# A change to a kernel

A Trainium2 kernel in raw Bass. Each change is traced through the code before it is run; then its result is given, and at the end why.

## The inputs

From the reference program:

~~~python
D_MODEL = 1024
BATCH = 1
SEQ = 256
DEPTH = 2
CTX_LEN = 256
GRID_W = 64
EPS = 1e-6
N_MOD = 9
D_FF = 2816
FNET_GROUPS = 4
FNET_GROUP_DIM = 128
FNET_DIM = FNET_GROUPS * FNET_GROUP_DIM
NA_HEADS = 8
NA_HEAD_DIM = 64
NA_DIM = NA_HEADS * NA_HEAD_DIM
NA_KH = 8
NA_KW = 16
AB_IN_DIM = FNET_DIM + 3 * NA_DIM
AB_OUT_DIM = FNET_DIM + NA_DIM
MLA_HEADS = 8
MLA_NOPE = 128
MLA_ROPE = 64
MLA_V = 128
MLA_Q_RANK = 384
MLA_KV_RANK = 128
MLA_IN_DIM = MLA_Q_RANK + MLA_KV_RANK + MLA_ROPE
ROPE_BASE = 10000.0
Q_BLOCK = 128
N_EVEN = (DEPTH + 1) // 2
N_ODD = DEPTH // 2
DEPTH_2 = 1
ATTN_GROUPS = ((128, 1), (512, 4), (2048, 16))
N_ATTN_GROUPS = 3
HEADS_PER_GROUP = 8
HEAD_DIM_A = 64
ATTN_GROUP_WIDTH = HEADS_PER_GROUP * HEAD_DIM_A
ATTN_QKV_WIDTH = N_ATTN_GROUPS * ATTN_GROUP_WIDTH
DN_HEADS = 8
DN_HEAD_DIM = 128
DN_WIDTH = DN_HEADS * DN_HEAD_DIM
CONV_WIDTH = 4
CHUNK = 64
N_EXPERT_GROUPS = 4
EXPERTS_PER_GROUP = 4
N_EXPERTS = N_EXPERT_GROUPS * EXPERTS_PER_GROUP
def setup_inputs(seed=0):
    out = dict(first_inputs(seed))
    for name, value in second_inputs(seed + 1).items():
        if name != "x":
            out[name + "_2"] = value
    return out
def setup_inputs(seed=0):
    import zlib
    import numpy as np
    out = dict(_drawn_inputs(seed))
    spreads = {}
    factors = {'norm_g': 3.672,
     'ab_rpb': 8.0,
     'mla_g_q': 8.0,
     'mla_g_kv': 8.0,
     'q_norm_2': 5.176,
     'k_norm_2': 8.0,
     'dn_out_norm_2': 2.88,
     'b_router_group_2': 5.364,
     'b_router_expert_2': 8.0,
     'norm_ple_2': 18.278}
    for name, (base, spread) in spreads.items():
        noise = np.random.default_rng([zlib.crc32(name.encode()), seed]).standard_normal(out[name].shape)
        drawn = base * np.exp(spread * noise) if base else spread * noise
        out[name] = __import__('jax').numpy.asarray(drawn.astype(out[name].dtype))
    for name, factor in factors.items():
        out[name] = (out[name] * factor).astype(out[name].dtype)
    return out
~~~

## The kernel

This version passes the check below. Parts that the changes do not touch are left out, as marked.

~~~python
from contextlib import ExitStack, contextmanager
import numpy as np
import concourse.bass as bass
from concourse import mybir
F32 = mybir.dt.float32
F32R = mybir.dt.float32r
ALU = mybir.AluOpType
ACT = mybir.ActivationFunctionType
AX = mybir.AxisListType
P = 128
D = 1024
KT = D // P
SEQ = 256
TOK = 2 * SEQ
QT = SEQ // P
N_MOD = 9
FF_TILES = 2816 // P
N_EXPERTS = 16
EXP_TILES = N_EXPERTS * 2
EPS = 1e-6
NEG = -1e30
# ... lines 22 to 34 stand in the diff
    ("up2", 44, UNIT, (11, 11, 11, 11)), ("down2", 24, UNIT, (2, 2, 2, 2)),
    ("mla_in", 5, UNIT, (2, 1, 1, 1)), ("mla_uq", 6, 6 * P, (3, 3, 3, 3)),
# ... lines 37 to 47 left out
SIZES = {name: n for name, _, n, _ in STREAM}
FIRST, COUNT, READS = {}, {}, {}
_u, _r = 0, (1, 1, 1, 1)
for _name, _n, _, _g in STREAM:
    FIRST[_name], COUNT[_name], READS[_name] = _u, _n, _r
# ... lines 53 to 64 stand in the diff
    ("norm_ple", KT), ("a_log", 8), ("dt_bias", 8), ("b_router", 20),
]
# ... lines 67 to 72 left out
    def __init__(self, sem, start=0):
        self.sem, self.base, self.k = sem, start, 0
# ... lines 75 to 85 left out
        for (t, per), s in zip(tallies, starts):
            t.base, t.k = i * per + s, 0
        yield i
        for t, per in tallies:
            assert t.k == per, (t.k, per)
    for (t, per), s in zip(tallies, starts):
        t.base, t.k = s + n * per, 0
# ... lines 93 to 95 left out
    half = (i[:, None] // 64 == i[None, :] // 64).astype(float)
    base = np.concatenate([eye, np.ones((P, P)), half], 1)
# ... lines 98 to 117 left out
    add = [np.where(o, 0.0, NEG) for o in ok]
    by_residue = n.reshape(P, 2).T.reshape(-1)
    add = [a[by_residue][:, by_residue] for a in add]
# ... lines 121 to 124 left out
    up = np.where(i[None, :] >= i[:, None], 0.0, NEG)
# ... lines 126 to 140 left out
def chunk_maker(inputs):
# ... lines 142 to 155 left out
        n, _, kt, _ = a.shape
        per = -(-kt // 8)
# ... lines 158 to 162 left out
    def pack(w, per):
        a = fm(w)
        n, _, kt, _ = a.shape
# ... lines 166 to 175 stand in the diff
    uq = f["mla_w_uq"][0].reshape(384, 8, 192)
    uq = np.concatenate([uq[:, :, :128].reshape(384, 1024), uq[:, :, 128:].reshape(384, 512)], 1)
# ... lines 178 to 184 stand in the diff
        "mla_o": units(f["mla_w_o"][0]),
        "b_qk": units(w_in[:, :3072]), "b_v": moving(w_in[:, 3072:4608]), "b_conv": units(w_in[:, 4608:7680]),
# ... lines 187 to 191 left out
    }
# ... lines 193 to 202 stand in the diff
    feat = lambda a: a.T.reshape(-1, P, a.shape[0]).transpose(1, 0, 2)
    rows = lambda v: np.broadcast_to(v.reshape(1, -1), (P, v.size))
    cond = np.stack([cols(f["c"][0]), cols(f["c_ctx"])], 2).reshape(P, -1)
# ... lines 206 to 228 left out
def build_program(nc, dram, out, last_phase="ple"):
    ctx = ExitStack()
    phases = PHASES[:PHASES.index(last_phase) + 1]
    with ctx:
        def sb(name, shape, dt=F32):
            return ctx.enter_context(nc.sbuf_tensor(name, shape, dt))
# ... lines 235 to 241 stand in the diff
        A = FF_TILES * TOK
# ... lines 243 to 247 left out
        base = sb("base", [P, 3 * P])
# ... lines 249 to 254 left out
        mods = sb("mods", [P, 2 * N_MOD * KT, 2])
        gains = sb("gains", [P, 6, KT, 2])
        cond = sb("cond", [P, KT, 2])
# ... lines 258 to 274 left out
        h_hi, h_lo = (view(h_all[:, j * H:(j + 1) * H], (KT, TOK)) for j in range(2))
# ... lines 276 to 279 left out
        def P_(name):
            a, b = PCOL[name]
            return par[:, a:b]
        lin = ctx.enter_context(nc.psum_tensor("lin", [P, 4, 512], F32))
# ... lines 284 to 289 stand in the diff
        inner_ready = sem("inner_ready")
        vec, act_own = sem("vector_step"), sem("scalar_step")
        made = {}
        def S(name):
            if name not in made:
                made[name] = sem(name)
            return made[name]
        A_U, A_Q, A_K, A_V = (j * 2048 for j in range(4))
        A_DFT, A_BIAS, A_FV, A_P, A_PT, A_OSB = 8192, 9472, 13568, 14592, 16128, 17664
        M_CQ, M_CKV, M_KR, M_QR = 0, 768, 1280, 1792
        M_CQH, M_CQL, M_CKH, M_CKL = 2816, 3584, 4352, 4864
        M_KRR, M_QRR, M_QN, M_KN, M_V, M_P, M_PT, M_ROPE, M_OSB = (
            5376, 5888, 6912, 8960, 13056, 17152, 18688, 20224, 20864)
        B_QK, B_V, B_BANDS, B_SC, B_P, B_PT, B_OSB = 0, 6144, 9216, 10240, 11776, 13312, 14848
        OA_HI, OA_LO = 20480, 21504
# ... lines 305 to 388 left out
        NORMS = {
            "ffn0": (0, TOK, "load"), "mixer_a": (1, TOK, "down0"), "ffn1": (2, TOK, "ab_out"),
            "ffn2": (3, TOK, "down1"), "mla": (4, TOK, "down2"), "ffn3": (5, SEQ, "mla_o"),
            "attn_b": (6, SEQ, "down3"), "moe": (7, SEQ, "b_out"), "ple": (8, SEQ, "exp_down"),
        }
        NORM_AFTER = {src: ph for ph, (_, _, src) in NORMS.items()}
# ... lines 395 to 410 left out
        def norm_shift(n, k, s):
# ... lines 412 to 421 stand in the diff
            view(small[:, 32:48], (2, 8)), view(small[:, 48:64], (2, 8)), view(small[:, 64:80], (2, 8)),
# ... lines 423 to 430 left out
        new_v, state, mixed = W(D_A, 16, P), W(D_T, 8, P), W(D_T + 1024, 8, P)
# ... lines 432 to 440 left out
        def scalar_delta(act, group_norm):
# ... lines 442 to 448 stand in the diff
                w = view(P_("conv_w"), (24, 4))
                w = w[:, 4 * i + j] if isinstance(i, int) else wide(w[:, bass.ds(i * 4 + j, 1)])
                act.wait_ge(units_done, i * 4 + FIRST["b_conv"] + j + 1)
                if not isinstance(i, int) or 4 * i + j >= 2:
                    act.wait_ge(S("conv_done"), i * 4 + j - 1)
                act.activation(gbuf[j % 2][:, 0:SEQ], lin[:, j, 0:SEQ], ACT.Copy, scale=w[:, 3:4]).then_inc(S("conv_first"), 1)
# ... lines 455 to 631 left out
        def vector_moe(dve, own, link):
# ... lines 633 to 668 left out
            for tt in range(2):
                ins = dve.tensor_tensor(combine[:, tt].rearrange("p (g e) -> p g e", g=4),
                                        r_hot[:, tt].unsqueeze(2).broadcast_to([P, 4, 4]),
                                        r_w[:, tt].unsqueeze(1).broadcast_to([P, 4, 4]), ALU.mult)
# ... lines 673 to 712 stand in the diff
            else:
# ... lines 714 to 725 stand in the diff
            "moe": ["exp_up", "exp_down"], "ple": ["ple_gate", "ple_w"],
        }
        @block.sync
        def _(sp):
# ... lines 730 to 736 stand in the diff
        def _(pool):
            for ph in phases:
                if ph == "mixer_a":
                    pool.wait_ge(lin_read[3], READS["down0 end"][3])
                    pool.dma_start(W(A_DFT, 1280), dram["c_dft"]).then_inc(S("dft_in"), 16)
                    pool.dma_start(W(A_BIAS, 4096), dram["bias"].rearrange("p a b c -> p (a b c)")).then_inc(S("bias_in"), 16)
# ... lines 743 to 757 left out
        def _(act):
# ... lines 759 to 762 left out
            def done_here(ins):
                act.wait_ge(act_own, own.inc(ins))
            def norm_root(ph):
                n, cols, src = NORMS[ph]
                for k in range(KT if src == "load" else KT - 1):
                    if src == "load":
# ... lines 769 to 779 stand in the diff
            def norm_high(ph):
                n, cols, _ = NORMS[ph]
# ... lines 782 to 800 left out
                        one(0, j)
# ... lines 802 to 824 stand in the diff
                items = group_norms(kind)
# ... lines 826 to 877 left out
            def high_part(groups, g, g0):
                _, (dv, hi, _) = groups[g]
                act.wait_ge(S("ot_full"), g0 + g + 1)
                act.activation(hi, out_tiles(dv), ACT.Copy).then_inc(S("ot_hi"), 1)
# ... lines 882 to 896 stand in the diff
                    for n in range(12):
                        act.wait_ge(units_done, FIRST["ab_uqk"] + n + 1)
                        act.activation(W(A_U, 12, TOK)[:, n], lin[:, n % 4], ACT.Copy,
                                       scale=NA_SCALE if n // 4 == 1 else 1.0).then_inc(lin_read[n % 4], 1)
                    for b in range(4):
                        act.wait_ge(units_done, FIRST["ab_v"] + 4)
# ... lines 903 to 957 left out
        def _(dve):
            own = Tally(vec)
            item, group = [0], [0]
# ... lines 961 to 976 stand in the diff
                    link(dve.tensor_copy(whi[s][:, 0:n], r[:, 0:n]))
                dve.tensor_tensor(wlo[s][:, 0:n], r[:, 0:n], whi[s][:, 0:n].bitcast(F32), ALU.subtract)\
                    .then_inc(weights_split, 1)
            def begin(stage):
                for j in range(LOOK):
                    split(stage, 0, j)
# ... lines 983 to 990 left out
            def through(stage, turn=None):
                bs, n = body(stage), COUNT[stage]
                whole, rest = divmod(n, bs)
                def one(i, j, last):
                    if last:
                        split_ahead(stage, i * bs + j)
                    else:
# ... lines 998 to 1005 stand in the diff
                else:
                    loops = 0
# ... lines 1008 to 1028 left out
            def norm(ph):
                n, cols, _ = NORMS[ph]
                if n:
                    norm_mean(ph)
                dve.wait_ge(S("rstd_rows"), n + 1)
                for t in range(KT + 1):
                    if t < KT:
                        for s in range(cols // SEQ):
                            c = slice(s * SEQ, (s + 1) * SEQ)
                            rows = rstd_rows[:, c]
                            if ph == "attn_b":
                                link(dve.scalar_tensor_tensor(x[:, t, c], x[:, t, c], P_("final_g")[:, t:t + 1], rows,
                                                              ALU.mult, ALU.mult))
                                rows = rstd_rows[:, SEQ:TOK]
                            ins = dve.scalar_tensor_tensor(W(0, KT, TOK)[:, t, c], x[:, t, c], norm_gain(ph, t, s), rows,
                                                           ALU.mult, ALU.mult)
                        ins.then_inc(S("h_scaled"), 1)
                    if t >= 1:
                        k = t - 1
                        dve.wait_ge(S("h_hi_ready"), 8 * n + k + 1)
                        for s in range(cols // SEQ):
                            c = slice(s * SEQ, (s + 1) * SEQ)
# ... lines 1051 to 1058 stand in the diff
                ins.then_inc(S("squares_added"), 1)
            def last_square(stage, cols):
                d = KT - 1
                for sq, gain in squares_for(NORM_AFTER[stage]):
# ... lines 1063 to 1065 left out
                        xs = sq[:, d, 0:cols]
                    ins = dve.tensor_tensor(sq[:, d, 0:cols], xs, xs, ALU.mult)
# ... lines 1068 to 1076 stand in the diff
                    row = combine_rows[:, bass.ds(i, 1), :].rearrange("p a t -> p (a t)") if not isinstance(i, int) \
                        else combine_rows[:, i]
                    link(dve.tensor_tensor(g, g, row, ALU.mult))
                dve.tensor_tensor(g, g, lin[:, j, 0:cols], ALU.mult).then_inc(lin_read[j], 1)
                dve.wait_ge(lin_read[j], i + READS[stage][j] + 1)
                hi, lo = (e_hi, e_lo) if experts else (a_hi, a_lo)
                at = lambda v: (v[:, t, 0:cols] if isinstance(t, int)
                                else v[:, bass.ds(t, 1), 0:cols].rearrange("p a t -> p (a t)"))
                link(dve.tensor_copy(at(hi), g))
                dve.tensor_tensor(at(lo), g, at(hi).bitcast(F32), ALU.subtract).then_inc(inner_ready, 1)
            def ffn_up(stage, cols):
                def ffn_turn(i, j):
                    if j % 2:
                        inner(stage, cols, i, j)
                def expert_turn(i, j):
                    ffn_turn(i, j)
                through(stage, expert_turn if stage == "exp_up" else ffn_turn)
            def add_to_x(stage, j_unit, d, scale_of, cols):
# ... lines 1095 to 1102 stand in the diff
                    xs = x[:, d, t]
# ... lines 1104 to 1169 left out
            def low_part(groups, g, g0):
                _, (dv, hi, lo) = groups[g]
                dve.wait_ge(S("ot_hi"), g0 + g + 1)
                dve.tensor_tensor(lo, out_tiles(dv), hi.bitcast(F32), ALU.subtract).then_inc(S("ot_done"), 1)
            dve.memset(zero[:, :], 0.0)
            link(dve.memset(eps[:, :], EPS))
            for b in range(4):
# ... lines 1177 to 1237 stand in the diff
                    norm(ph)
                    through("ab_uqk")
                    through("ab_v")
                    for b in range(4):
                        dve.wait_ge(lin_read[b], READS["ab_v end"][b])
# ... lines 1243 to 1301 left out
                if ph == "ple":
# ... lines 1303 to 1310 left out
                    for n in range(8):
                        dve.wait_ge(units_done, FIRST["ple_w"] + n // 4 + 1)
                        t = W(8192, 8, SEQ)[:, n]
                        dve.tensor_tensor(t, lin[:, n % 4, 0:SEQ], t, ALU.mult).then_inc(lin_read[n % 4], 1)
# ... lines 1315 to 1318 left out
        @block.tensor
# ... lines 1320 to 1329 stand in the diff
            def stationary(out_, slot, cols, hi, lo, start, stop, norm_of=None):
                for n, c in enumerate(cols):
                    if norm_of:
                        pe.wait_ge(S("h_ready"), 8 * NORMS[norm_of][0] + n + 1)
                    a, b = whi[slot][:, c * P:(c + 1) * P], wlo[slot][:, c * P:(c + 1) * P]
                    pe.matmul(out_, a, hi[n], start=start and n == 0, stop=False)
                    pe.matmul(out_, a, lo[n], start=False, stop=False)
                    ins = pe.matmul(out_, b, hi[n], start=False, stop=stop and n == len(cols) - 1)
                return ins
# ... lines 1339 to 1343 left out
            def norm(ph):
                n, cols, src = NORMS[ph]
                nt = cols // P
                squares = squares_for(ph)
                def add_up(k, start, stop):
                    for q, (sq, _) in enumerate(squares):
                        for c in range(nt):
                            ins = pe.matmul(sum_cols[:, q * nt + c:q * nt + c + 1], sq[:, k, c * P:(c + 1) * P], ones[:, 0:1],
                                            start=start and q == c == 0,
# ... lines 1353 to 1363 stand in the diff
                ins.then_inc(S("sums_done"), 1)
                pe.wait_ge(S("rstd_ready"), n + 1)
                for c in range(nt * len(squares)):
                    ins = pe.matmul(rstd_rows[:, c * P:(c + 1) * P], rstd[:, c:c + 1].to_broadcast([P, P]), ident,
                                    start=True, stop=True)
                ins.then_inc(S("rstd_rows"), 1)
# ... lines 1370 to 1387 left out
            def panels(stage, cols, norm_of=None, beside=None, between=None):
                hi, lo = tiles(h_hi, cols), tiles(h_lo, cols)
                def one(i, j):
# ... lines 1391 to 1406 stand in the diff
                else:
                    for i in range(first, n):
                        for j in range(4):
# ... lines 1410 to 1428 stand in the diff
                    pe.wait_ge(S("mods_copied"), n)
# ... lines 1430 to 1468 stand in the diff
                    g = group[0]
# ... lines 1470 to 1557 left out
                return ins
# ... lines 1559 to 1577 stand in the diff
                if ph == "mixer_a":
                    panels("ab_uqk", TOK, ph)
                    for j in range(4):
                        slot = ready("ab_v", 0, j)
# ... lines 1582 to 1811 left out
    dram = {n: nc.dram_tensor(n, a.shape, mybir.dt.from_np(a.dtype), kind="ExternalInput").ap() for n, a in arrays.items()}
# ... lines 1813 to 1817 left out
~~~

## The check

Each version is built for the chip and then run in the instruction-level simulator with its race detector on. The run must end, and the outputs must be finite and agree with the reference within bounds. A version can fail by a data race, a semaphore race, a deadlock, NaN or inf, wrong values, a read of memory that it has not written, or a refusal by the build. The simulator fills memory that was never written with NaN and refuses most reads of bytes that still belong to an earlier tile.

## Change 1, to the kernel above

~~~diff
--- before.py
+++ after.py
@@ -22,13 +22,11 @@
 UNIT = 8 * P
 SLOTS = 4
 LOOK = 3
-MIX_LOOK = 2
 FIRST_GROUP = 3
 NA_SCALE = 64 ** -0.5
 MLA_SCALE = 192 ** -0.5
 STREAM = [
-    ("ada", 24, UNIT, (0, 0, 0, 0)), ("mix", 160, UNIT, (10, 10, 10, 10)),
-    ("up0", 4, UNIT, (1, 1, 1, 1)), ("down0", 24, UNIT, (2, 2, 2, 2)),
+    ("up0", 44, UNIT, (11, 11, 11, 11)), ("down0", 24, UNIT, (2, 2, 2, 2)),
     ("ab_uqk", 12, UNIT, (3, 3, 3, 3)), ("ab_v", 4, UNIT, (1, 1, 1, 1)),
     ("ab_out", 8, UNIT, (2, 2, 2, 2)),
     ("up1", 44, UNIT, (11, 11, 11, 11)), ("down1", 24, UNIT, (2, 2, 2, 2)),
@@ -53,12 +51,51 @@
     _u, _r = _u + _n, tuple(a + b for a, b in zip(_r, _g))
     READS[_name + " end"] = _r
 NEXT_STAGE = {a[0]: b[0] for a, b in zip(STREAM, STREAM[1:])}
-N_ADA = 2 * 9 * D // 1536
-ADA_UNITS = 12
-ADA_FIRST = COUNT["ada"] // ADA_UNITS
-MIX_TURNS = COUNT["mix"] // 16
-SPLIT0 = N_ADA * ADA_UNITS
-assert ADA_FIRST + MIX_TURNS == N_ADA and ADA_FIRST * 1536 == 3 * D
+def body(stage):
+    return 12 if stage.startswith("down") else 16 if stage == "exp_down" else 4
+N_ADA = 2 * 9 * D // 2048
+PAIRS = 8 * N_ADA
+REGIONS = (("up0", "down0"), ("up1", "down1"))
+REGION_PAIRS = (PAIRS - 8) // len(REGIONS)
+POSITION = {name: (r, COUNT[region[0]] if name == region[1] else 0) for r, region in enumerate(REGIONS) for name in region}
+def pair_after(stage, j):
+    if stage not in POSITION:
+        return None
+    r, at = POSITION[stage]
+    m, odd = divmod(at + j - 2, 2)
+    return None if odd or not 0 <= m < REGION_PAIRS else 8 + r * REGION_PAIRS + m
+def group_after(stage, j):
+    p = pair_after(stage, j) if j >= 0 else None
+    return p // 8 if p is not None and p % 8 == 7 else None
+def load_order():
+    order = [("pair", p) for p in range(8)]
+    for name, n, _, _ in STREAM:
+        r, at = POSITION.get(name, (None, 0))
+        for j in range(n):
+            q = at + j
+            if r is not None and q >= 6 and q % 2 == 0:
+                order.append(("pair", 8 + r * REGION_PAIRS + (q - 6) // 2))
+            order.append((name, j))
+        if r is not None and at:
+            order.append(("pair", 8 + (r + 1) * REGION_PAIRS - 1))
+    return order
+def load_plan():
+    holder, loads, plan = [None] * SLOTS, [0] * SLOTS, {}
+    for name, j in load_order():
+        if name == "pair":
+            b = j % 2 if j < 8 else 1
+            slots = (2 * b, 2 * b + 1)
+        else:
+            slots = ((POSITION[name][1] + j) % 2 if name in POSITION else (FIRST[name] + j) % SLOTS,)
+        waits = sorted({holder[q] for q in slots if holder[q]})
+        for q in slots:
+            holder[q] = (name, j)
+        if name != "pair":
+            loads[slots[0]] += 1
+        plan[name, j] = (slots[0], loads[slots[0]], waits)
+    return plan
+PLAN = load_plan()
+PAIR_LOADS = {p: sum(1 for o in range(p + 1) if (o % 2 if o < 8 else 1) == (p % 2 if p < 8 else 1)) for p in range(PAIRS)}
 PARAMS = [
     ("cond", KT * 2), ("ada_b", 2 * N_MOD * KT), ("norm_g", 6 * KT), ("final_g", KT), ("g_q", 3), ("g_kv", 1),
     ("norm_mix", KT), ("q_norm", 1), ("k_norm", 1), ("conv_w", 24 * 4), ("dn_norm", 1), ("norm_ffn", KT),
@@ -166,10 +203,9 @@
         a = a.reshape(n // per, per, P, kt, P).transpose(0, 2, 1, 3, 4)
         return np.ascontiguousarray(a).reshape(n // per, P, per * kt * P)
     def by_group(w):
-        a = w.reshape(2, KT, P, -1).transpose(1, 2, 0, 3).reshape(KT, P, N_ADA, 3, 512)
-        return a.transpose(2, 0, 3, 1, 4).reshape(-1, 2, P, 512).transpose(0, 2, 1, 3).reshape(-1, P, UNIT)
+        a = w.reshape(2, KT, P, -1).transpose(1, 2, 0, 3).reshape(KT, P, N_ADA, 2048)
+        return np.ascontiguousarray(a.transpose(2, 0, 1, 3)).reshape(PAIRS, P, 2048)
     f = inputs
-    ada = by_group(f["ada_w"])
     w_in = f["w_in_2"][0]
     ab, ml = f["ab_w_in"][0], f["mla_w_in"][0]
     rope_w = ml[:, 512:]
@@ -178,7 +214,6 @@
     eg = f["w_expert_gate_2"][0].reshape(16, D, 256).transpose(1, 0, 2).reshape(D, 4096)
     eu = f["w_expert_up_2"][0].reshape(16, D, 256).transpose(1, 0, 2).reshape(D, 4096)
     out = {
-        "ada": ada[:COUNT["ada"]],
         "ab_uqk": units(ab[:, :1536]), "ab_v": moving(ab[:, 1536:]), "ab_out": units(f["ab_w_out"][0]),
         "mla_in": units(np.concatenate([ml, rope_w], 1)),
         "mla_uq": pack(uq, 2), "mla_uk": pack(f["mla_w_uk"][0], 4), "mla_uv": moving(f["mla_w_uv"][0], 512, 1),
@@ -193,10 +228,9 @@
     for n in range(4):
         out[f"up{n}"] = up(f["ffn_w_gate"][n // 2, n % 2], f["ffn_w_up"][n // 2, n % 2])
         out[f"down{n}"] = down(f["ffn_w_down"][n // 2, n % 2])
-    mixed = out["up0"][:4 * MIX_TURNS].reshape(4 * MIX_TURNS, 1, P, UNIT)
-    out["mix"] = np.concatenate([mixed, ada[COUNT["ada"]:].reshape(4 * MIX_TURNS, 3, P, UNIT)], 1)
-    out["up0"] = out["up0"][4 * MIX_TURNS:]
-    return {k: v.reshape(COUNT[k], P, SIZES[k]) for k, v in out.items()}
+    out = {k: v.reshape(COUNT[k], P, SIZES[k]) for k, v in out.items()}
+    out["ada"] = by_group(f["ada_w"])
+    return out
 def host_inputs(inputs):
     f = {k: np.asarray(v) for k, v in inputs.items()}
     cols = lambda v: v.reshape(-1, P).T
@@ -235,7 +269,8 @@
         def sem(name):
             return ctx.enter_context(nc.semaphore(name))
         x = sb("x", [P, KT, TOK])
-        raw = [sb(f"raw{s}", [P, UNIT]) for s in range(SLOTS)]
+        raw_all = sb("raw_all", [P, SLOTS * UNIT])
+        raw = [raw_all[:, s * UNIT:(s + 1) * UNIT] for s in range(SLOTS)]
         whi = [sb(f"whi{s}", [P, UNIT], F32R) for s in range(SLOTS)]
         wlo = [sb(f"wlo{s}", [P, UNIT], F32R) for s in range(SLOTS)]
         H = KT * TOK
@@ -284,6 +319,8 @@
         pair = [ctx.enter_context(nc.psum_tensor(f"pair{j}", [P, 2, 512], F32)) for j in range(2)]
         norm_bank = pair[1][:, 1]
         raw_loaded = [sem(f"raw_loaded{s}") for s in range(SLOTS)]
+        pair_loaded = [sem(f"pair_loaded{b}") for b in range(2)]
+        pairs_done = sem("pairs_done")
         weights_split = sem("weights_split")
         units_done = sem("units_done")
         lin_read = [sem(f"lin_read{b}") for b in range(4)]
@@ -412,10 +449,6 @@
             return mod(n // 3, (0, 3, 6)[n % 3], k, s) if n < 6 else zero[:, :]
         def mod(layer, m, k, s):
             return mods[:, layer * 72 + m * 8 + k, s:s + 1]
-        def body(stage):
-            return 12 if stage.startswith("down") else 16 if stage in ("exp_down", "mix") else 4
-        def step(stage):
-            return 4 if stage == "mix" else 1
         def width(stage, j):
             return 6 * P if stage.startswith("down") and j % 3 == 2 else SIZES[stage]
         beta, alpha, minus_abs, soft, decay_rate, gate = (
@@ -442,7 +475,7 @@
             def conv_high(i, j):
                 u0 = FIRST["b_conv"] + j
                 slot, u = u0 % SLOTS, i * 4 + u0
-                act.wait_ge(raw_loaded[slot], (i + u0 // SLOTS + 1) * 16)
+                act.wait_ge(raw_loaded[slot], (i + PLAN["b_conv", j][1]) * 16)
                 act.wait_ge(units_done, u - SLOTS + 1)
                 act.activation(whi[slot][:, :], raw[slot][:, :], ACT.Copy).then_inc(S("conv_high"), 1)
             def conv_first(i, j):
@@ -673,40 +706,37 @@
             ins.then_inc(S("combine_ready"), 1)
             dve.wait_ge(S("comb_read"), 8)
         block = ctx.enter_context(nc.Block())
+        def unit_waits(sp, stage, j):
+            for name, n in PLAN[stage, j][2]:
+                if name == "pair":
+                    sp.wait_ge(pairs_done, n + 1)
+                else:
+                    sp.wait_ge(weights_split, FIRST[name] + n + 1)
+        def load_pair(sp, p):
+            b = p % 2 if p < 8 else 1
+            unit_waits(sp, "pair", p)
+            sp.dma_start(raw_all[:, 2 * b * UNIT:2 * (b + 1) * UNIT], dram["w_ada"][p]).then_inc(pair_loaded[b], 16)
         def load_unit(sp, stage, i, j):
-            bs = body(stage)
-            u0 = FIRST[stage] + j
             n = width(stage, j)
-            u = i * bs + u0
-            first = isinstance(i, int) and i == 0
-            if stage == "ada" and first:
-                pass
-            elif stage == "ada" or (stage == "mix" and (j % 4 or (first and j == 0))) or (stage == "up0" and j % 4):
-                sp.wait_ge(units_done, u - SLOTS + 1)
-            elif stage == "mix":
-                sp.wait_ge(weights_split, i * 4 + j // 4)
-            elif stage == "up0":
-                sp.wait_ge(weights_split, 4 * MIX_TURNS)
+            slot = PLAN[stage, j][0]
+            if isinstance(i, int):
+                u = i * body(stage) + j
+                slot = PLAN[stage, u][0]
+                unit_waits(sp, stage, u)
+                src = dram["w_" + stage][u][:, 0:n]
             else:
-                sp.wait_ge(weights_split, u - SLOTS + 1 - SPLIT0)
-            src = dram["w_" + stage][bass.ds(i * bs + j, 1)].rearrange("a p n -> p (a n)")[:, 0:n]
-            sp.dma_start(raw[u0 % SLOTS][:, 0:n], src).then_inc(raw_loaded[u0 % SLOTS], 16)
+                sp.wait_ge(weights_split, i * body(stage) + (FIRST[stage] + j - SLOTS + 1))
+                src = dram["w_" + stage][bass.ds(i * body(stage) + j, 1)].rearrange("a p n -> p (a n)")[:, 0:n]
+            sp.dma_start(raw[slot][:, 0:n], src).then_inc(raw_loaded[slot], 16)
         def load_stage(sp, stage):
             bs = body(stage)
             whole, rest = divmod(COUNT[stage], bs)
-            first = 0
-            if stage == "mix":
-                load_unit(sp, stage, 0, 0)
-                turn = lambda i, n: [load_unit(sp, stage, i, j if j % 4 else j + 4) for j in range(16) if j < 12 or j % 4 or n]
-                turn(0, 1)
-                with sp.Fori(1, MIX_TURNS - 1) as i:
-                    turn(i, 1)
-                return turn(MIX_TURNS - 1, 0)
-            if stage == "ada":
-                for j in range(bs):
-                    load_unit(sp, stage, 0, j)
-                first = 1
+            first = 1
+            for j in range(min(bs, COUNT[stage])):
+                load_unit(sp, stage, 0, j)
             if whole - first >= 2:
+                for u in range(bs, whole * bs):
+                    assert PLAN[stage, u][2] == [(stage, u - SLOTS)] and PLAN[stage, u][0] == PLAN[stage, u % bs][0]
                 with sp.Fori(first, whole) as i:
                     for j in range(bs):
                         load_unit(sp, stage, i, j)
@@ -714,12 +744,17 @@
                 for i in range(first, whole):
                     for j in range(bs):
                         load_unit(sp, stage, i, j)
-            for j in range(rest):
+            for j in range(rest if whole else 0):
                 load_unit(sp, stage, whole, j)
-        TILE0 = {"up0": 2 * MIX_TURNS}
-        INNER = {"mix": 0, "up0": 2 * MIX_TURNS, "up1": FF_TILES, "up2": 2 * FF_TILES, "up3": 3 * FF_TILES, "exp_up": 4 * FF_TILES}
+        def load_region(sp, r):
+            for name, j in load_order():
+                if name == "pair" and 0 <= j - 8 - r * REGION_PAIRS < REGION_PAIRS:
+                    load_pair(sp, j)
+                elif name in REGIONS[r]:
+                    load_unit(sp, name, j // body(name), j % body(name))
+        INNER = {"up0": 0, "up1": FF_TILES, "up2": 2 * FF_TILES, "up3": 3 * FF_TILES, "exp_up": 4 * FF_TILES}
         PHASE_STAGES = {
-            "ada": ["ada"], "ffn0": ["mix", "up0", "down0"], "mixer_a": ["ab_uqk", "ab_v", "ab_out"],
+            "ada": [], "ffn0": ["up0", "down0"], "mixer_a": ["ab_uqk", "ab_v", "ab_out"],
             "ffn1": ["up1", "down1"], "ffn2": ["up2", "down2"],
             "mla": ["mla_in", "mla_uq", "mla_uk", "mla_uv", "mla_o"], "ffn3": ["up3", "down3"],
             "attn_b": ["b_qk", "b_v"], "delta": ["b_conv", "b_z", ], "merge": ["b_gates", "branch_a", "branch_b", "b_out"],
@@ -730,7 +765,12 @@
             for name, dst in (("params", par[:, :]), ("c_base", base[:, :])):
                 sp.dma_start(dst, dram[name]).then_inc(S("params_in"), 16)
             sp.dma_start(x[:, :, :], dram["x_t"]).then_inc(S("x_in"), 16)
+            for p in range(8):
+                load_pair(sp, p)
             for ph in phases:
+                if ph in ("ffn0", "ffn1"):
+                    load_region(sp, int(ph[3]))
+                    continue
                 for stage in PHASE_STAGES[ph]:
                     load_stage(sp, stage)
         @block.gpsimd
@@ -769,11 +809,19 @@
                         if k == 0:
                             act.wait_ge(S("x_in"), 16)
                     else:
+                        if src in POSITION:
+                            for j in range(3 * k - 1, 3 * k + 2):
+                                if group_after(src, j) is not None:
+                                    copy_modulations(group_after(src, j))
                         act.wait_ge(lin_read[k % 4], READS[src][k % 4] + k // 4 + 1)
                     for dst, gain in squares_for(ph):
                         scale = 1.0 if gain is None else gain[:, k:k + 1]
                         ins = act.activation(dst[:, k, 0:cols], x[:, k, 0:cols], ACT.Square, scale=scale)
                     ins.then_inc(S("sq_ready"), 1)
+                if src in POSITION:
+                    for j in range(3 * KT - 4, 3 * KT):
+                        if group_after(src, j) is not None:
+                            copy_modulations(group_after(src, j))
                 act.activation(small[:, 16:17], ones[:, 0:1], ACT.Sqrt)
                 act.wait_ge(S("mean_ready"), n + 1)
                 act.activation(rstd, inv_mean, ACT.Sqrt).then_inc(S("rstd_ready"), 1)
@@ -802,23 +850,21 @@
             def ffn_turn(stage, cols, i):
                 for j in range(2):
                     g = 2 * j
-                    act.wait_ge(units_done, i * (4 * step(stage)) + FIRST[stage] + g * step(stage) + 1)
+                    act.wait_ge(units_done, i * 4 + FIRST[stage] + g + 1)
                     act.wait_ge(inner_ready, i * 2 + INNER[stage] + j + 1)
                     act.activation(gbuf[j][:, 0:cols], lin[:, g, 0:cols], ACT.Silu).then_inc(lin_read[g], 1)
+                    if stage in POSITION and group_after(stage, 4 * i + g) is not None:
+                        copy_modulations(group_after(stage, 4 * i + g))
             def ffn(stage, cols):
-                if COUNT[stage] == 4:
-                    return ffn_turn(stage, cols, 0)
-                with act.Fori(0, COUNT[stage] // (4 * step(stage))) as i:
+                if stage in POSITION:
+                    for i in range(COUNT[stage] // 4):
+                        ffn_turn(stage, cols, i)
+                    return
+                with act.Fori(0, COUNT[stage] // 4) as i:
                     ffn_turn(stage, cols, i)
-                    if stage == "mix":
-                        copy_modulations(i + ADA_FIRST)
             def copy_modulations(n):
-                at = FIRST["ada"] + n * ADA_UNITS if isinstance(n, int) else None
-                if at is None:
-                    act.wait_ge(units_done, (n - ADA_FIRST) * 16 + FIRST["mix"] + 16)
-                else:
-                    act.wait_ge(units_done, at + ADA_UNITS)
-                if not (isinstance(n, int) and n == 0):
+                act.wait_ge(pairs_done, 8 * n + 8)
+                if n:
                     act.wait_ge(S("ada_turned"), n)
                 act.activation(ada_row[:, :], pair[0][:, 0], ACT.Copy).then_inc(S("ada_copied"), 1)
             def group_norm(kind):
@@ -882,15 +928,12 @@
             act.wait_ge(S("params_in"), 32)
             act.activation(cond[:, :, :], view(P_("cond"), (KT, 2)), ACT.Silu).then_inc(S("cond_ready"), 1)
             norm_root("ffn0")
-            for n in range(ADA_FIRST):
-                copy_modulations(n)
+            copy_modulations(0)
             for ph in phases:
                 if ph in NORMS:
                     if ph != "ffn0":
                         norm_root(ph)
                     norm_high(ph)
-                if ph == "ffn0":
-                    ffn("mix", TOK)
                 if ph in ("ffn0", "ffn1", "ffn2", "ffn3"):
                     ffn("up" + ph[3], TOK if ph != "ffn3" else SEQ)
                 if ph == "mixer_a":
@@ -961,16 +1004,20 @@
             def link(ins):
                 dve.wait_ge(vec, own.inc(ins))
             def split(stage, i, j):
-                bs, st = body(stage), step(stage)
-                j, i = j % (bs // st), i + j // (bs // st)
-                u0 = FIRST[stage] + j * st
-                u, s, n = i * bs + u0, j % SLOTS if stage == "mix" else u0 % SLOTS, width(stage, j)
-                r = raw[u0 % SLOTS]
-                dve.wait_ge(raw_loaded[u0 % SLOTS], (i * (bs // SLOTS) + u0 // SLOTS + 1) * 16)
-                if stage == "up0":
-                    dve.wait_ge(units_done, FIRST["mix"] + 16 * (MIX_TURNS - 1) + 4 * j + 1)
+                bs = body(stage)
+                j, i = j % bs, i + j // bs
+                u0 = FIRST[stage] + j
+                u, s, n = i * bs + u0, u0 % SLOTS, width(stage, j)
+                if isinstance(i, int):
+                    slot, loads, _ = PLAN[stage, i * bs + j]
                 else:
-                    dve.wait_ge(units_done, u - SLOTS * st + 1)
+                    slot, loads, _ = PLAN[stage, j]
+                    assert all(PLAN[stage, k][:2] == (slot, loads + k // SLOTS - j // SLOTS) for k in range(j, COUNT[stage], bs))
+                    loads = i * (bs // SLOTS) + loads
+                r = raw[slot]
+                dve.wait_ge(raw_loaded[slot], loads * 16)
+                if not isinstance(u, int) or u >= SLOTS:
+                    dve.wait_ge(units_done, u - SLOTS + 1)
                 if stage == "b_conv" and not (isinstance(i, int) and i == 0 and j < LOOK):
                     dve.wait_ge(S("conv_high"), i * 4 + j - LOOK + 1)
                 else:
@@ -998,8 +1045,10 @@
                         split(stage, i, j + LOOK)
                     if turn:
                         turn(i, j)
+                    if isinstance(i, int) and group_after(stage, i * bs + j - 2) is not None:
+                        take_modulations(group_after(stage, i * bs + j - 2))
                 loops = whole - 1 if rest == 0 else whole - (1 if rest < LOOK else 0)
-                if loops >= 2:
+                if loops >= 2 and stage not in POSITION:
                     with counted(dve, loops, (own, per_turn(stage, turn))) as i:
                         for j in range(bs):
                             one(i, j, False)
@@ -1051,8 +1100,7 @@
                             ins = dve.scalar_tensor_tensor(h_lo[:, k, c], W(0, KT, TOK)[:, k, c], norm_shift(n, k, s),
                                                            h_hi[:, k, c].bitcast(F32), ALU.add, ALU.subtract)
                         ins.then_inc(S("h_ready"), 1)
-            def add_squares(stage, d, cols):
-                ph = NORM_AFTER[stage]
+            def add_squares(ph, d, cols):
                 for sq, _ in squares_for(ph):
                     dve.wait_ge(S("sq_ready"), squares_before(ph) + d + 1)
                     ins = dve.tensor_tensor(sq[:, 0, 0:cols], sq[:, 0, 0:cols], sq[:, d, 0:cols], ALU.add)
@@ -1068,9 +1116,9 @@
                 ins.then_inc(S("last_squared"), 1)
             def inner(stage, cols, i, j):
                 p = j // 2
-                t = i * 2 + (p + TILE0.get(stage, 0))
+                t = i * 2 + p
                 experts = stage == "exp_up"
-                dve.wait_ge(units_done, i * (4 * step(stage)) + FIRST[stage] + j * step(stage) + 1)
+                dve.wait_ge(units_done, i * 4 + FIRST[stage] + j + 1)
                 dve.wait_ge(lin_read[j - 1], i + READS[stage][j - 1] + 1)
                 g = gbuf[p][:, 0:cols]
                 if experts:
@@ -1095,8 +1143,8 @@
                 b = d % 4
                 if d >= 2:
                     if d > 2:
-                        dve.wait_ge(S("squares_added"), 6 * (NORMS[NORM_AFTER[stage]][0] - 1) + d - 2)
-                    add_squares(stage, d - 1, cols)
+                        dve.wait_ge(S("squares_added"), 7 + 6 * (NORMS[NORM_AFTER[stage]][0] - 1) + d - 2)
+                    add_squares(NORM_AFTER[stage], d - 1, cols)
                 dve.wait_ge(units_done, j_unit + 1)
                 for s in range(cols // SEQ):
                     t = slice(s * SEQ, (s + 1) * SEQ)
@@ -1177,61 +1225,36 @@
                 dve.sem_inc(lin_read[b], 1)
             dve.sem_inc(inner_ready, 2)
             dve.memset(pair[0][:, 0], 0.0).then_inc(S("sums_cleared"), 1)
+            for k in range(1, KT):
+                if k > 1:
+                    dve.wait_ge(S("squares_added"), k - 1)
+                add_squares("ffn0", k, TOK)
             norm_mean("ffn0")
+            MADE_OF = {0: ([(0, 0)], []), 1: ([], [(0, 2)]), 2: ([(0, 1)], []), 3: ([(0, 2)], []), 4: ([], [(0, 8)]),
+                       5: ([(1, 0)], [(1, 2)]), 6: ([(1, 1)], []), 7: ([], []), 8: ([(1, 2)], [(1, 8)])}
             def take_modulations(n):
                 dve.wait_ge(S("ada_turned"), n + 1)
-                src = pair[0][:, 1].rearrange("p (c g r) -> p g c r", c=4, g=4)[:, 0:3, :, 0:2]
-                dst = mods[:, bass.ds(n * 12, 12), :].rearrange("p (g c) s -> p g c s", g=3)
-                dve.tensor_copy(dst, src).then_inc(S("mods_copied"), 1)
-            def finish_modulations(t0, t1, scales, halved):
-                link(dve.tensor_tensor(mods[:, t0:t1, :], mods[:, t0:t1, :],
-                                       P_("ada_b")[:, t0:t1].unsqueeze(2).broadcast_to([P, t1 - t0, 2]), ALU.add))
-                for layer, n in scales:
-                    r = layer * 72 + (1, 4, 7)[n] * 8
-                    g = P_("norm_g")[:, (layer * 3 + n) * 8:(layer * 3 + n) * 8 + 8].unsqueeze(2).broadcast_to([P, 8, 2])
-                    link(dve.scalar_tensor_tensor(gains[:, layer * 3 + n], mods[:, r:r + 8, :], 1.0, g, ALU.add, ALU.mult))
+                src = pair[0][:, 1].rearrange("p (c g r) -> p g c r", c=4, g=4)[:, :, :, 0:2]
+                dst = mods[:, 16 * n:16 * n + 16, :]
+                dve.tensor_copy(dst.rearrange("p (g c) s -> p g c s", g=4), src).then_inc(S("mods_copied"), 1)
+                dve.wait_ge(S("mods_copied"), n + 1)
+                link(dve.tensor_tensor(dst, dst, P_("ada_b")[:, 16 * n:16 * n + 16].unsqueeze(2).broadcast_to([P, 16, 2]), ALU.add))
+                scales, halved = MADE_OF[n]
+                for layer, k in scales:
+                    r = layer * 72 + (1, 4, 7)[k] * 8
+                    g = P_("norm_g")[:, (layer * 3 + k) * 8:(layer * 3 + k) * 8 + 8].unsqueeze(2).broadcast_to([P, 8, 2])
+                    link(dve.scalar_tensor_tensor(gains[:, layer * 3 + k], mods[:, r:r + 8, :], 1.0, g, ALU.add, ALU.mult))
                 for layer, m in halved:
                     r = layer * 72 + m * 8
                     link(dve.tensor_scalar(mods[:, r:r + 8, :], mods[:, r:r + 8, :], 0.5, None, ALU.mult))
-            for n in range(ADA_FIRST):
-                take_modulations(n)
-            dve.wait_ge(S("mods_copied"), ADA_FIRST)
+            begin("up0")
             dve.wait_ge(S("params_in"), 32)
-            finish_modulations(0, 12 * ADA_FIRST, [(0, 0)], [(0, 2)])
-            def mix():
-                def turn(i, last):
-                    for j in range(4):
-                        if not last or j < 4 - MIX_LOOK:
-                            split("mix", i, j + MIX_LOOK)
-                        else:
-                            split("up0", 0, j - (4 - MIX_LOOK))
-                        if j % 2:
-                            inner("mix", TOK, i, j)
-                        if j == 1 and not (isinstance(i, int) and i == 0):
-                            take_modulations(i + (ADA_FIRST - 1))
-                turn(0, False)
-                starts = own.value
-                with dve.Fori(1, MIX_TURNS - 1) as i:
-                    own.base, own.k = i * 6 + (starts - 6), 0
-                    turn(i, False)
-                    assert own.k == 6
-                own.base, own.k = starts + 6 * (MIX_TURNS - 2), 0
-                turn(MIX_TURNS - 1, True)
-                take_modulations(N_ADA - 1)
-                dve.wait_ge(S("mods_copied"), N_ADA)
-                finish_modulations(12 * ADA_FIRST, 144, [(0, 1), (0, 2), (1, 0), (1, 1), (1, 2)], [(0, 8), (1, 2), (1, 8)])
+            take_modulations(0)
             for ph in phases:
                 if ph.startswith("ffn"):
                     n = ph[3]
                     layer, m, cols = int(n) // 2, (2, 8)[int(n) % 2], TOK if ph != "ffn3" else SEQ
-                    if n == "0":
-                        for j in range(MIX_LOOK):
-                            split("mix", 0, j)
                     norm(ph)
-                    if n == "0":
-                        mix()
-                        for j in range(MIX_LOOK, LOOK):
-                            split("up0", 0, j)
                     ffn_up("up" + n, cols)
                     down("down" + n, cols, layer, m)
                 if ph == "mixer_a":
@@ -1320,10 +1343,7 @@
         def _(pe):
             item, group, squares = [0], [0], [0]
             def ready(stage, i, j):
-                if stage == "mix":
-                    pe.wait_ge(weights_split, i * 4 + j + 1)
-                    return j
-                pe.wait_ge(weights_split, i * body(stage) + (FIRST[stage] + j - SPLIT0 + 1))
+                pe.wait_ge(weights_split, i * body(stage) + (FIRST[stage] + j + 1))
                 return (FIRST[stage] + j) % SLOTS
             def bank_free(stage, b, nth):
                 pe.wait_ge(lin_read[b], nth + READS[stage][b])
@@ -1353,11 +1373,10 @@
                                             stop=stop and (q, c) == (len(squares) - 1, nt - 1))
                     return ins
                 if src == "load":
-                    for k in range(KT):
-                        pe.wait_ge(S("sq_ready"), k + 1)
-                        ins = add_up(k, k == 0, k == KT - 1)
+                    pe.wait_ge(S("squares_added"), 7)
+                    ins = add_up(0, True, True)
                 else:
-                    pe.wait_ge(S("squares_added"), 6 * n)
+                    pe.wait_ge(S("squares_added"), 7 + 6 * n)
                     add_up(0, True, False)
                     pe.wait_ge(S("last_squared"), n)
                     ins = add_up(KT - 1, False, True)
@@ -1391,16 +1410,20 @@
                     slot = ready(stage, i, j)
                     bank_free(stage, j % 4, i)
                     stationary(lin[:, j % 4, 0:cols], slot, range(KT), hi, lo, True, True).then_inc(units_done, 1)
+                    if isinstance(i, int):
+                        modulations_after(stage, 4 * i + j)
                 n = COUNT[stage] // 4
                 first = 0
                 if norm_of:
                     first_group(stage, cols, norm_of, beside)
+                    for j in range(FIRST_GROUP):
+                        modulations_after(stage, j)
                     if between:
                         between()
                     for j in range(FIRST_GROUP, 4):
                         one(0, j)
                     first = 1
-                if n - first > 1:
+                if n - first > 1 and stage not in POSITION:
                     with pe.Fori(first, n) as i:
                         for j in range(4):
                             one(i, j)
@@ -1410,19 +1433,21 @@
                             one(i, j)
             def tiles(v, cols):
                 return [v[:, k, 0:cols] for k in range(KT)]
-            def sum_modulations(n, u):
-                at = FIRST["ada"] + u if isinstance(n, int) and n < ADA_FIRST else FIRST["mix"] + u // 3 * 4 + u % 3 + 1
-                s = at % SLOTS
-                turn = at // SLOTS + 1 + (3 * n if isinstance(n, int) and n < ADA_FIRST else 0)
-                if isinstance(n, int) and n < ADA_FIRST:
-                    pe.wait_ge(raw_loaded[s], turn * 16)
-                else:
-                    pe.wait_ge(raw_loaded[s], (n - ADA_FIRST) * 64 + turn * 16)
-                for half in range(2):
-                    k, b = divmod(2 * u + half, 3)
-                    ins = pe.matmul(pair[0][32 * b:32 * b + 2, 0], cond[:, k, :], raw[s][:, half * 512:(half + 1) * 512],
-                                    start=k == 0, stop=k == KT - 1)
-                ins.then_inc(units_done, 1)
+            def sum_modulations(p):
+                n, k = divmod(p, 8)
+                b = p % 2 if p < 8 else 1
+                pe.wait_ge(pair_loaded[b], PAIR_LOADS[p] * 16)
+                if n and k == 0:
+                    pe.wait_ge(S("ada_copied"), n)
+                for g in range(4):
+                    at = 2 * b * UNIT + 512 * g
+                    ins = pe.matmul(pair[0][32 * g:32 * g + 2, 0], cond[:, k, :], raw_all[:, at:at + 512], start=k == 0, stop=k == 7)
+                ins.then_inc(pairs_done, 1)
+            def modulations_after(stage, j):
+                if pair_after(stage, j) is not None:
+                    sum_modulations(pair_after(stage, j))
+                if group_after(stage, j - 1) is not None:
+                    turn_modulations(group_after(stage, j - 1))
             def turn_modulations(n):
                 pe.wait_ge(S("ada_copied"), n + 1)
                 if not (isinstance(n, int) and n == 0):
@@ -1430,39 +1455,30 @@
                 for c in range(4):
                     ins = pe.transpose(pair[0][:, 1, c * P:(c + 1) * P], ada_row[:, c * P:(c + 1) * P], ident)
                 ins.then_inc(S("ada_turned"), 1)
-            def mix():
-                hi, lo = tiles(h_hi, TOK), tiles(h_lo, TOK)
-                def turn(i):
-                    first = isinstance(i, int)
-                    for j in range(4):
-                        slot = ready("mix", i, j)
-                        bank_free("mix", j, i)
-                        stationary(lin[:, j], slot, range(KT), hi, lo, True, True, "ffn0" if first and j == 0 else None)\
-                            .then_inc(units_done, 1)
-                        if j == 0 and not first:
-                            turn_modulations(i + (ADA_FIRST - 1))
-                        for u in range(3 * j, 3 * j + 3):
-                            sum_modulations(i + ADA_FIRST, u)
-                turn(0)
-                with pe.Fori(1, MIX_TURNS) as i:
-                    turn(i)
-                turn_modulations(N_ADA - 1)
             def ffn(up, down_, cols, beside=None, between=None):
                 panels(up, cols, NORM_OF[up], beside, between)
                 hi, lo = (e_hi, e_lo) if up == "exp_up" else (a_hi, a_lo)
                 total = EXP_TILES if up == "exp_up" else FF_TILES
                 per = COUNT[down_] // KT
-                with pe.Fori(0, 2) as i:
+                def four(i):
                     for d in range(4):
                         bank_free(down_, d, i)
                         for j in range(per):
                             slot = ready(down_, i, d * per + j)
                             ks = list(range(8 * j, min(total, 8 * j + 8)))
                             if d == 0:
-                                pe.wait_ge(inner_ready, INNER[up] - TILE0.get(up, 0) + ks[-1] + 1 + 2)
+                                pe.wait_ge(inner_ready, INNER[up] + ks[-1] + 1 + 2)
                             stationary(lin[:, d, 0:cols], slot, range(len(ks)), [hi[:, k, 0:cols] for k in ks],
                                        [lo[:, k, 0:cols] for k in ks], j == 0, j == per - 1).then_inc(units_done, 1)
-            NORM_OF = {"up0": None, "up1": "ffn1", "up2": "ffn2", "up3": "ffn3", "exp_up": "moe"}
+                            if isinstance(i, int):
+                                modulations_after(down_, (4 * i + d) * per + j)
+                if down_ in POSITION:
+                    four(0)
+                    four(1)
+                else:
+                    with pe.Fori(0, 2) as i:
+                        four(i)
+            NORM_OF = {"up0": "ffn0", "up1": "ffn1", "up2": "ffn2", "up3": "ffn3", "exp_up": "moe"}
             def group_norm(kind):
                 items = group_norms(kind)
                 for sources, mat, _, _ in items:
@@ -1559,19 +1575,13 @@
             pe.wait_ge(S("cond_ready"), 1)
             pe.wait_ge(S("params_in"), 32)
             pe.wait_ge(S("sums_cleared"), 1)
-            for n in range(ADA_FIRST):
-                if n:
-                    pe.wait_ge(S("ada_copied"), n)
-                for u in range(ADA_UNITS):
-                    sum_modulations(n, u)
-                if n == 0:
-                    norm("ffn0")
-                turn_modulations(n)
+            for p in range(8):
+                sum_modulations(p)
+            norm("ffn0")
+            turn_modulations(0)
             for ph in phases:
                 if ph in NORMS and ph != "ffn0":
                     norm(ph)
-                if ph == "ffn0":
-                    mix()
                 if ph.startswith("ffn"):
                     n = ph[3]
                     ffn("up" + n, "down" + n, SEQ if n == "3" else TOK)
~~~

### Trace

1. Hunks in order.
 - Constants and STREAM: "ada" and "mix" go; up0 becomes 44 units with reads (11, 11, 11, 11).
 - Plan: `load_order`, `load_plan`, `PLAN` and `PAIR_LOADS` are new. `N_ADA` is 9, `PAIRS` 72, `REGION_PAIRS` 32.
 - Host: `by_group` gives [72, 128, 2048].
 - Memory and semaphores: `raw_all` replaces four raw tensors; `pair_loaded` and `pairs_done` are added.
 - `conv_high`, `split` and the SP loaders take slot and count from `PLAN`.
 - ACT: `copy_modulations` moves into `norm_root` and `ffn_turn`.
 - DVE: squares of ffn0 are now added on DVE; `take_modulations` finishes its own group.
 - PE: `sum_modulations(p)` uses four quadrants of `pair[0][:, 0]`; up0, down0, up1 and down1 are unrolled.

2. Host layout. `ada_w` (2, 1024, 9216) becomes (KT, P, 9, 2048), then (9, 8, P, 2048). Pair p = 8n + k therefore holds K-tile k of columns 2048n onward. Group g of 512 goes to partition 32g; after the transpose its value lies at c·128 + 32g + r. The view `(c g r) -> p g c r` is copied to `(g c)`, giving tile 16n + 4g + c, and 9·16 = 144 tiles fill mods.

3. Is an output at partitions 96:98 legal? The Trainium skill's TensorE page allows output start partitions 0, 32, 64 and 96. Its PSUM page makes `first_mm` clear only the written quadrants, so four `start=k == 0` groups in one bank stay independent. The operands are fp32 and N is 512, one bank.

4. First loads. Pairs 0 to 7 alternate between slots (0,1) and (2,3), pair p waiting for p−2. up0 unit 0 takes slot 0 and waits `pairs_done >= 7`; unit 1 likewise in slot 1; unit 2 waits for the split of unit 0. Pair 8 takes slots 2 and 3, waits `pairs_done >= 8`, and precedes unit 6. `PAIR_LOADS[8]` is 4 + 1 = 5, matching `pair_loaded[1]`. Each slot has one DMA in flight, so partial increments of two transfers cannot mix.

5. Does PE wait for a pair that SP cannot reach? Pair 8+m runs after unit 2m+2. SP reaches it after issuing unit 2m+5, which waits for split 2m+3. DVE does that split at turn 2m, needing `units_done` 2m. For m=0, split 3 comes at turn 0 with no `units_done` wait. For m=7, split 17 is at turn 14 and needs 14 units; PE has done 17. For m=31, the pair comes after unit 67, which needs split 65 at turn 62, while PE has done unit 64. No cycle.

6. Group 1: pair 15 follows unit 16. ACT copies after the Silu of unit 16 (i=4, g=0), whose `inner_ready` wait is 9: two initial plus tiles 0 to 6, units up to 13. PE turns after unit 17 on `ada_copied` 2. DVE takes at turn 18, after split 21. PE needs only split 17, made at turn 14. PE starts the next group only after `ada_copied`, ACT rewrites `ada_row` only after `ada_turned`, and PE rewrites `pair[0][:, 1]` only after `mods_copied`.

7. Groups in down0 fall at units 48 and 64, j=4 and j=20. In `norm_root`, k=1 covers j 2 to 4; k=6 covers 17 to 19; the tail covers 20 to 23. Each is copied once. At j=4 ACT has waited only for d=0. PE turns after j=5, already having incremented `units_done`, and DVE takes at j=6; d=2's squares need k=1, which follows the copy. At j=20, ACT's k=6 needs the add of d=6 at DVE turn 20, whose unit is already counted. The turn after j=21 and the take at j=22 follow. up1/down1 have the same shape.

8. Region edges. ab_uqk starts at unit 68, slot 0: units 0 and 1 wait for splits of down0 22 and 23, made at turns 19 and 20. Unit 2 waits `pairs_done >= 40`, met at j=20, before DVE wants it at turn 23. up1 starts at unit 92; pair 40 waits for splits of ab_out 6 and 7, so no staged weight is overwritten unread. For later symbolic loops, SP waits `i * body + FIRST + j − 3`, and the asserts compare it with `PLAN`. `split` counts i·(bs//4) + loads, one load per slot per four units.

9. Counts with the new FIRST. Pairs touch neither `units_done` nor `weights_split`, and FIRST no longer counts modulation units, so dropping `SPLIT0` in `ready` fits. `INNER` begins at 0; each up0 turn adds two tiles. Banks get one read per turn: Silu for even, `inner` for odd, eleven each.

10. Are modulations made before use? Group n holds chunks 2n and 2n+1. Group 0 makes gain (0,0) from chunk 1. Group 1 halves (0,2) before down0. Groups 2 and 3 give chunks 4 and 7. Group 4 halves (0,8) before down1. Group 5 has layer-1 chunks 1 and 2, group 6 chunk 4, group 8 chunks 7 and 8. `MADE_OF` agrees. Each copy is followed by the `mods_copied` wait and the rest use `link`, covering the same-engine read hazard.

11. Start-up order. DVE clears the bank, adds squares, runs `norm_mean`, begins up0, then waits `ada_turned`. ACT squares, makes rstd, then copies group 0. PE sums eight pairs, norms, then turns. The add of k=2 waits `squares_added` 1; seven increments meet PE's wait of 7. Later phases add six each: `7 + 6 * n` fits, and d=3 waits for 7 + 6(n−1) + 1.

12. Does `add_squares("ffn0", ...)` wait correctly? It waits `squares_before(ph) + d + 1`; ACT gives eight `sq_ready`. With zero the last wait is 8 and is met; a formula giving 1 would ask for 9 and hang. The definition is left out, so this stays open.

13. PSUM across phases. Attention may use `pair[0]` between regions. Its reads feed ab_out, on which the norm before up1 depends, so pair 40's write follows them. In the other direction, the take of group 4 precedes the last down0 add that the next norm needs. Stale rows other than 0 and 1 of a quadrant are not selected. Hidden uses of `pair[0]` cannot be examined.

14. Forecast: no printed line yields a fault. The riskiest new access is the pair DMA into slots 2 and 3 at region starts, closed by `unit_waits(sp, "pair", p)`; the riskiest unseen count is `squares_before("ffn0")`, whose failure would be a hang. A pass is expected.

Verdict before the run: it passes the check (chance of passing: 75 in 100).

### Result

The version passed the check.

## Why change 1 passed

A near version deadlocked:

~~~text
DeadlockException: Deadlock detected!
simulate(): machine quiescent with 6 timeline(s) still parked — deadlock:
  Core 0: DVE waits for ACT, ACT waits for SP, SP waits for DVE.
  The program has branches, so an instruction said to be still to come may never run.
  Core 0: DVE is stuck at I-6020 (TensorTensor, kernel.py:1025): conv_high (Sem149) is 0 and must be >= 1. ACT I-2379 (Activation, kernel.py:480) would add 1, but comes 1 instruction after I-2378, where ACT is stuck; 8 more instructions would add to it.
[cut]
~~~

From that version to this one:

~~~diff
--- before.py
+++ after.py
@@ -476,5 +476,5 @@
                 u0 = FIRST["b_conv"] + j
                 slot, u = u0 % SLOTS, i * 4 + u0
-                act.wait_ge(raw_loaded[slot], (i + u0 // SLOTS + 1) * 16)
+                act.wait_ge(raw_loaded[slot], (i + PLAN["b_conv", j][1]) * 16)
                 act.wait_ge(units_done, u - SLOTS + 1)
                 act.activation(whi[slot][:, :], raw[slot][:, :], ACT.Copy).then_inc(S("conv_high"), 1)
~~~

It could most easily have broken in the ACT copy of b_conv weights, which waits on `raw_loaded[slot]` by count. The change puts up0/down0 and up1/down1 (68 units each) into slots 0 and 1 only, by `(POSITION[name][1] + j) % 2`, and loads slots 2 and 3 there by pairs that raise `pair_loaded`. Both regions start at a multiple of four (0 and 92). The two regions together give slots 0 and 1 68 loads each on `raw_loaded` and slots 2 and 3 none, where the old formula counts 34 on every slot.

The near version kept `(i + u0 // SLOTS + 1) * 16`, 34 loads (544) too many on slots 2 and 3 and 34 too few on slots 0 and 1. The first `conv_high` increment is what `split` needs at j = 3. The message shows it at 0, ACT parked at I-2378 just before I-2379 and waiting for SP, DVE waiting for ACT, and SP waiting for DVE's splits. Of the two waits in front of that activation only the one on `raw_loaded` is raised by SP, so it is the parked one. FIRST["b_conv"] is not printed, but the slot must be 2 or 3, because on slots 0 and 1 the old count is too low to block.

`PLAN["b_conv", j][1]` counts real loads per slot and keeps it right. On slots 0 and 1 the old wait would pass early (not run). The rule comes from the code: where a slot's next load waits for the reader of the one before, a wait on that slot's semaphore must equal the increments issued to it up to and including the load it guards.

The trace in hindsight. The forecast was right. One statement is false in a detail: step 1 says that `conv_high` takes slot and count from `PLAN`, but it takes only the count; its slot is still `u0 % SLOTS`, which agrees with `PLAN` outside the two regions. Recounting confirms `PAIR_LOADS[8]` as 5, the waits of 7 and 8 on the first units and pair 8, groups at units 16, 32, 48 and 64, and the split turns of steps 5 and 8. The decisive place was not tested: step 1 lists `conv_high`, and step 8 checks counts only in `split` and the SP loader, so the ACT wait that hung the near version was never recounted. Step 12 rested on the left-out `squares_before`; the pass settles that it does not hang. Step 13's unseen uses of `pair[0]` raised no fault in the simulator; the chip stays unproved.

To carry over. When a change redistributes loads over slots or moves some to another semaphore, recount every wait on the old per-slot semaphores on every engine, including a copy of the formula outside the main split and load code.
